# A change to a kernel

A Trainium2 kernel in raw Bass. Each change is traced through the code before it is run; then its result is given, and at the end why.

## The inputs

From the reference program:

~~~python
D_MODEL = 1024
BATCH = 1
SEQ = 1024
DEPTH = 1
DEC_BATCH = 8
DEC_SEQ = 1
PAST_LEN = 4096
PAGE_SIZE = 128
R_HEADS = 8
R_HEAD = 64
D_R = R_HEADS * R_HEAD
W_LORA = 64
A_LORA = 64
D_SHIFT = 3 * D_R + W_LORA + A_LORA
RWKV_SPLITS = (D_R, 2 * D_R, 3 * D_R, 3 * D_R + W_LORA)
RWKV_GN_EPS = 64e-5
N_HEADS = 8
N_KV = 2
HEAD_DIM = 64
D_N = N_HEADS * HEAD_DIM
D_KV = N_KV * HEAD_DIM
CMP_LEN = 32
CMP_STRIDE = 16
CMP_RATIO = CMP_LEN // CMP_STRIDE
SEL_BLOCK = 64
SEL_RATIO = SEL_BLOCK // CMP_STRIDE
N_SELECT = 16
WINDOW = 512
Q_BLOCK = 128
N_BRANCH = 3
P_DIM = 256
NORM_EPS = 1e-6
IN_SIZES = (D_SHIFT, D_R, D_N, D_KV, D_KV, D_KV, D_KV, D_KV, D_KV, N_BRANCH * N_HEADS, D_N, 2 * D_MODEL)
IN_SPLITS = tuple(int(c) for c in np.cumsum(IN_SIZES)[:-1])
D_IN = sum(IN_SIZES)
kernel_name = 'hybrid_rwkv7_nsa_decode_step'
~~~

The reference program's inputs, by name, type and shape:

~~~text
x_prompt: float32 [1, 1024, 1024]
x_sample: float32 [8, 1, 1024]
cache_k_cmp: float32 [1, 320, 128, 2, 64]
cache_v_cmp: float32 [1, 320, 128, 2, 64]
cache_k_sel: float32 [1, 320, 128, 2, 64]
cache_v_sel: float32 [1, 320, 128, 2, 64]
cache_k_win: float32 [1, 8, 512, 2, 64]
cache_v_win: float32 [1, 8, 512, 2, 64]
state_wkv: float32 [1, 8, 8, 64, 64]
state_shift: float32 [1, 8, 1664]
page_table: int32 [8, 32]
p_prompt: float32 [1, 1, 1024, 256]
p_sample: float32 [1, 8, 1, 256]
norm_g: float32 [1, 1024]
w_in: float32 [1, 1024, 6040]
rwkv_mu: float32 [1, 1664]
rwkv_w0: float32 [1, 512]
rwkv_wB: float32 [1, 64, 512]
rwkv_a0: float32 [1, 512]
rwkv_aB: float32 [1, 64, 512]
rwkv_k_k: float32 [1, 512]
rwkv_k_a: float32 [1, 512]
rwkv_r_k: float32 [1, 8, 64]
rwkv_ln_w: float32 [1, 512]
rwkv_ln_b: float32 [1, 512]
cmp_w1: float32 [1, 2, 2, 16, 64, 64]
cmp_b1: float32 [1, 2, 64]
cmp_w2: float32 [1, 2, 64, 64]
proj_r: float32 [1, 512, 1024]
proj_n: float32 [1, 512, 1024]
w_out: float32 [1, 1024, 1024]
w_pe: float32 [1, 256, 1024]
pe_norm_g: float32 [1, 1024]
w_pg: float32 [1, 1024, 1024]
final_norm_g: float32 [1024]
~~~

## The kernel

This version passes the check below. Parts that the changes do not touch are left out, as marked.

~~~python
from contextlib import ExitStack
import concourse.bass as bass
from concourse import mybir
F32 = mybir.dt.float32
I32 = mybir.dt.int32
ALU = mybir.AluOpType
ACT = mybir.ActivationFunctionType
AX = mybir.AxisListType
P = 128
D = 1024
KC = D // P
NP = 1024
# ... lines 13 to 425 left out
                nc.scalar.activation(sd[0:m, i:i + 1], ss[0:m, i:i + 1], ACT.Sqrt, bias=eps[0:m], scale=1.0 / D).then_inc(rooted, 1)
                if i >= 2:
                    turned_out(i - 2)
            for i in (NT - 1, NT):
                turned_out(i)
            for u, (n, g) in enumerate(order):
                act.wait_ge(summed, u + 1)
                nc.scalar.activation(k.zT[:, Z_TILES[n], g * CG:(g + 1) * CG], k.ps[:, u % 6, 0:CG], ACT.Copy).then_inc(copied, 1)
                if g == 2:
                    act.wait_ge(copied, u + 1)
                    if n == Z_FIRST + 2:
                        act.wait_ge(mixed, 1)
                        nc.scalar.activation(k.zT[0:HD, ZT - 1, :], k.zT[0:HD, ZT - 1, :], ACT.Tanh).then_inc(lora_in, 1)
                    nc.scalar.activation(zlast[:, Z_TILES[n], :], k.zT[:, Z_TILES[n], NP - 1:TT], ACT.Copy).then_inc(saved, 1)
            act.wait_ge(last_t, 1)
            for b in range(4):
                n = min(4, ZT - 4 * b) * P
                nc.scalar.activation(k.last_rows[:, b * 512:b * 512 + n], k.ps[0:NB + 1, b, 0:n],
                                     ACT.Copy).then_inc(last_o, 1)
            act.wait_ge(lora_in, 1)
        @block.vector
        def _(dve):
            dve.wait_ge(zeroed, 5)
            nc.vector.memset(k.bdones[0:HD, 0:HD], 1.0).then_inc(made, 1)
            nc.vector.memset(k.bdones[HD:P, HD:P], 1.0).then_inc(made, 1)
            dve.wait_ge(vec_t, 1)
            nc.vector.tensor_copy(k.vec[:], k.ps[:, 0, 0:NV]).then_inc(vec_o, 1)
            def turned_out(i):
                m = tokens(i)
                dve.wait_ge(turned, 2 * i + 2)
                for c in range(4):
                    last = nc.vector.tensor_scalar(k.xnT[:, 4 + c, i * P:i * P + m], k.ps[:, 7, c * P:c * P + m],
                                                   k.vec[:, V_NG + 4 + c:V_NG + 5 + c], None, ALU.mult)
                last.then_inc(out_v, 1)
            dve.wait_ge(vec_o, 1)
            for i in range(NT + 1):
                m = tokens(i)
                dve.wait_ge(rooted, i + 1)
                nc.vector.reciprocal(sd[0:m, i:i + 1], sd[0:m, i:i + 1]).then_inc(rs_done, 1)
                dve.wait_ge(rs_done, i + 1)
                nc.vector.tensor_scalar(xt[0:m, i, :], xt[0:m, i, :], sd[0:m, i:i + 1], None, ALU.mult).then_inc(normed, 1)
                if i:
                    turned_out(i - 1)
            turned_out(NT)
            nc.vector.tensor_scalar(k.omka[:], k.vec[:, V_KA:V_KA + NPAIR], -1.0, 1.0, ALU.mult, ALU.add).then_inc(vec_o, 1)
            dve.wait_ge(made, 2)
            nc.vector.tensor_scalar(k.bd64[:], k.bdones[:], 1.0 / HD, None, ALU.mult).then_inc(vec_o, 1)
            for p in range(NPAIR):
                nc.vector.tensor_scalar(k.bdrk[:, p, :], k.bdones[:], k.vec[:, V_RK + p:V_RK + p + 1], None,
                                        ALU.mult).then_inc(vec_o, 1)
            dve.wait_ge(st_t, 1)
            nc.vector.tensor_copy(st[:], k.ps[:, 7, 0:ZT * NB].rearrange("p (a b) -> p a b", b=NB)).then_inc(st_o, 1)
            for n, t in enumerate(Z_TILES):
                dve.wait_ge(saved, n + 1)
                dve.wait_ge(diffed, 3 * n + 3)
                nc.vector.scalar_tensor_tensor(out=k.zT[:, t, :], in0=d[:, n % ring, :],
                                               scalar=k.vec[:, V_MU + t:V_MU + t + 1], in1=k.zT[:, t, :],
                                               op0=ALU.mult, op1=ALU.add).then_inc(mixed, 1)
LEVELS = (2, 4, 8, 16, 32)
NU = 2 * NPAIR
HT = NP // 2
SIDE_TILES = 3 * NPAIR
# ... lines 488 to 496 stand in the diff
def load_side(sp, w, sems, w_rows, i):
    at = 0
    for first, width in side_columns(i // 3)[i % 3]:
        sp.dma_start(w[:, i % 2, :, at:at + width], w_rows[:, :, first:first + width]).then_inc(sems[i % 2], 16)
        at += width
def side_landed(i):
    return 16 * sum(len(side_columns(n // 3)[n % 3]) for n in range(i % 2, i + 1, 2))
def side_at(m, slot):
    early = SIDE_EARLY[-1]
    if m < 0:
        return SIDE_EARLY[slot]
    if m == 0:
        return early + sum(SIDE_FIRST[:slot])
    before = early + sum(SIDE_FIRST) + (m - 1) * sum(SIDE_SLOTS)
    n = before + sum((SIDE_LAST if m == NU else SIDE_SLOTS)[:slot])
    return SIDE_TOTAL if m == NU and slot == len(SIDE_LAST) else n
def rwkv_prompt(nc, k, x, o):
    with Stage(nc) as ctx:
        w, s = Named(), Named()
        def sb(name, shape):
            return ctx.enter_context(nc.sbuf_tensor(name, shape, F32))
        w.lora, w.side = k.lora, k.side_w
        w.sw, w.aa, w.ksq, w.kk, w.ba, w.kp, w.rk, w.cs, w.ei, w.en, w.ex = (sb(f"rw_{n}", [P, HT]) for n in (
            "sw", "aa", "ksq", "kk", "ba", "kp", "rk", "cs", "ei", "en", "ex"))
        w.rn, w.rs = sb("rw_rn", [P, 8]), sb("rw_rs", [P, 8])
        w.ends = sb("rw_ends", [P, 2, 8])
        w.RA, w.BK = sb("rw_RA", [P, 2, 2, 8, HD]), sb("rw_BK", [P, 2, 2, 8, HD])
        w.bon, w.oT = sb("rw_bonus", [P, 2, HT]), sb("rw_oT", [P, 2, HT])
        w.xc, w.sq = sb("rw_xc", [P, HT]), sb("rw_sq", [P, HT])
        w.Lm, w.Lb = sb("rw_Lm", [P, 2, 4, HD]), sb("rw_Lb", [P, 2, 8, HD])
        w.Gbr, w.Gka, w.Gkr = (sb(f"rw_{n}", [P, 2, 4, HD]) for n in ("Gbr", "Gka", "Gkr"))
        w.AY, w.WQ = sb("rw_AY", [P, 2, 4, 2, HD]), sb("rw_WQ", [P, 2, 4, 2, HD])
        w.V, w.B, w.K = (sb(f"rw_{n}", [P, 2, 4, HD]) for n in ("V", "B", "K"))
        w.X, w.XT, w.T1 = (sb(f"rw_{n}", [P, 8, HD]) for n in ("X", "XT", "T1"))
        w.MT, w.Ns, w.Rs = (t[:].rearrange("p (e c) n -> p e c n", e=2) for t in (w.X, w.XT, w.T1))
        w.SC = sb("rw_SC", [P, 17, HD])
        w.s_kxk, w.s_ksq, w.s_kps, w.s_rn = (sb(f"rw_s_{n}", [P, NPAIR, NB]) for n in ("kxk", "ksq", "kps", "rn"))
        w.s_wa = sb("rw_s_wa", [P, 2, NPAIR, NB])
        (s.lw, s.la, s.ssq, s.rnb, s.bonp, s.mean, s.varp, s.rsb) = (ctx.sem(f"rw_{n}_ps") for n in (
            "lora_w", "lora_a", "sumsq", "rnorm", "bonus", "mean", "var", "rstd"))
        (s.l, s.u, s.gk, s.ta, s.tv, s.tb, s.tk, s.y, s.t, s.xtp, s.x, s.wq, s.mn, s.mnr, s.step, s.o, s.st, s.side) = (
            ctx.sem(f"rw_{n}_ps") for n in ("l", "u", "gk", "ta", "tv", "tb", "tk", "y", "t", "xt", "x", "wq", "mn", "mnr", "step", "o",
                                            "state", "side"))
        (s.sgw, s.sga, s.ksqd, s.eid, s.end, s.endsd, s.exd, s.sqd, s.rnroot, s.rsroot) = (ctx.sem(f"rw_{n}_done") for n in (
            "sig_w", "sig_a", "k_squared", "ei", "en", "ends", "ex", "o_squared", "k_root", "o_root"))
        (s.a_out, s.v_out, s.b_out, s.k_out, s.y_out, s.xt_out, s.wq_out, s.o_out, s.side_out) = (
            ctx.sem(f"rw_{n}_out") for n in ("a", "v", "b", "k", "y", "xt", "wq", "o", "side"))
        (s.scan, s.kps, s.rnmax, s.rnd, s.kkd, s.ra1, s.bk1, s.bk0, s.bond, s.cent, s.vard, s.rsd, s.xnd, s.gnd, s.gno) = (
            ctx.sem(f"rw_{n}_done") for n in ("scan", "k_scale", "rn_max", "rn", "kk", "ra1", "bk1", "bk0", "bonus", "centred",
                                              "variance", "rs", "xn", "gn_scaled", "gn_gated"))
        (s.lm, s.xu, s.gbr, s.x0, s.gka, s.t_out, s.x_out, s.mnr_out, s.s_out, s.st_out) = (
            ctx.sem(f"rw_{n}_out") for n in ("lm", "xu", "gbr", "x0", "gk", "t1", "x", "mnr", "s", "st"))
        s.cx, s.kpd, s.rkd, s.bad, s.ra0, s.lb = (ctx.sem(f"rw_{n}_done") for n in ("cx", "kp", "rk", "ba", "ra0", "lb"))
        s.s_lora, s.s_ssq, s.s_bon, s.s_sig, s.s_root, s.s_act, s.s_dve = (ctx.sem(f"rw_s_{n}") for n in (
            "lora_ps", "sumsq_ps", "bonus_ps", "sigmoid", "root", "kept", "order"))
        block = ctx.enter_context(nc.Block())
        def half(q):
            return slice(q * HD, (q + 1) * HD)
        def tok(m):
            return slice(m % 2 * HT, (m % 2 + 1) * HT)
        def r_of(m):
            return k.zT[:, m // 2, tok(m)]
# ... lines 559 to 580 left out
        def _(sp):
            w_rows = x.w_in[0].rearrange("(c p) n -> p c n", p=P)
            for i in range(2, SIDE_TILES):
                sp.wait_ge(s.side, 3 * (i - 1))
                load_side(sp, w.side, k.in_side, w_rows, i)
# ... lines 586 to 589 left out
        def _(pe):
            def side(m, slot):
                for i in range(side_at(m, slot), side_at(m, slot + 1)):
                    g, c = i // KC, i % KC
                    t = g // 3
                    if g % 3 == 0 and c == 0:
                        pe.wait_ge(k.in_side[t % 2], side_landed(t))
                    if c == 0 and g >= 2:
                        pe.wait_ge(s.side_out, g - 1)
                    ins = nc.tensor.matmul(k.ps[:, SIDE_BANKS[g % 2], 0:CG], w.side[:, t % 2, c, :],
                                           k.xnT[:, c, g % 3 * CG:(g % 3 + 1) * CG], start=(c == 0), stop=(c == KC - 1))
                    if c == KC - 1:
                        ins.then_inc(s.side, 1)
# ... lines 603 to 690 left out
            side(-1, 0)
            sample_sumsq()
            side(-1, 1)
            k_norm(0)
            side(-1, 2)
            lora(1)
            bonus(0)
            side(-1, 3)
            for m in range(NU):
                z, first, after = m % 2, m % 2 * 8, m + 1 < NU
                side(m, 0)
# ... lines 702 to 713 left out
                        last = nc.tensor.matmul(k.ps[half(1 - e), 3, 256 + cp * HD:256 + (cp + 1) * HD], w.RA[hq, z, 1, c, :],
                                                w.BK[hq, z, 0, c, :], start=True, stop=True)
                last.then_inc(s.l, 1)
                if m:
                    pe.wait_ge(s.s_out, 8 * m + (m - 1) // 2 + 1)
                if m and z == 0:
                    pe.wait_ge(s.st_out, m // 2)
                if m == 0:
                    pe.wait_ge(s.bond, 1)
                for hq, he, q, e, cp, c in chunks():
                    if q:
                        for n, h in enumerate((he, half(1 - e))):
                            last = nc.tensor.matmul(k.ps[h, 1, cp * P + n * HD:cp * P + (n + 1) * HD], w.BK[hq, z, 0, c, :],
                                                    w.RA[hq, z, n, c, :], start=True, stop=True)
                    else:
                        last = nc.tensor.matmul(k.ps[he, 0, cp * P:(cp + 1) * P], w.BK[hq, z, 0, c, :], w.RA[hq, z, :, c, :],
                                                start=True, stop=True)
                last.then_inc(s.u, 1)
                side(m, 1)
                if after:
                    pe.wait_ge(s.sgw, m + 2)
                    pe.wait_ge(s.sga, m + 2)
                pe.wait_ge(s.x0, m + 1)
                for hq, he, q, e, cp, c in chunks():
                    last = nc.tensor.matmul(k.ps[he, 4 + q, cp * P:(cp + 1) * P], w.BK[hq, z, 1, c, :], w.RA[hq, z, :, c, :],
                                            start=True, stop=True)
                last.then_inc(s.gk, 1)
                for hq, he, q, e, cp, c in chunks():
                    last = nc.tensor.matmul(k.ps[half(e ^ q), 2 + q, cp * HD:(cp + 1) * HD], w.RA[hq, z, 1, c, :],
                                            k.ident[hq, hq], start=True, stop=True)
                last.then_inc(s.ta, 1)
                for n in range(5):
                    lv = 5 * m + n
                    if n == 0:
                        pe.wait_ge(s.gbr, m + 1)
                    pe.wait_ge(s.lb, lv + 1)
                    pe.wait_ge(s.xt_out, 6 * m + n + 1)
                    for q, e, cp, h, f, i in crossed(n):
                        last = nc.tensor.matmul(k.ps[half(h), f, i * HD:(i + 1) * HD], w.Lb[half(e ^ q), n % 2, q * 4 + cp, :],
                                                w.XT[half(e ^ q), t_slot(max(n - 1, 0), q, cp), :], start=True, stop=True)
                    last.then_inc(s.t, 1)
                    if n == 1:
                        pe.wait_ge(s.a_out, m + 1)
                        for cp in range(4):
                            last = nc.tensor.transpose(k.ps[:, 3, cp * P:(cp + 1) * P],
                                                       k.zT[:, 8 + m // 2, z * HT + cp * P:z * HT + (cp + 1) * P], k.ident[:])
                        last.then_inc(s.tv, 1)
                    elif n == 2:
                        pe.wait_ge(s.gka, m + 1)
                        pe.wait_ge(s.v_out, m + 1)
                        for hq, he, q, e, cp, c in chunks():
                            last = nc.tensor.matmul(k.ps[half(e ^ q), 2 + q, cp * HD:(cp + 1) * HD], w.Gka[he, q, cp, :],
                                                    w.V[he, q, cp, :], start=True, stop=True)
                        last.then_inc(s.y, 1)
                    elif n == 3:
                        pe.wait_ge(s.y_out, m + 1)
                        for cp in range(4):
                            last = nc.tensor.transpose(k.ps[:, 3, cp * P:(cp + 1) * P], w.BK[:, z, 0, 2 * cp:2 * cp + 2, :],
                                                       k.ident[:])
                        last.then_inc(s.tb, 1)
                    elif n == 4:
                        for cp in range(4):
# ... lines 776 to 781 stand in the diff
                    elif n == 2 and m:
# ... lines 783 to 789 stand in the diff
                    for q, e, cp, h, f, i in crossed(n):
                        last = nc.tensor.matmul(k.ps[half(e ^ q), f, 256 + i * HD:256 + (i + 1) * HD],
                                                w.X[half(h), x_slot(n, q, cp), :], w.T1[half(h), t_slot(n, q, cp), :],
                                                start=True, stop=True)
                    last.then_inc(s.xtp, 1)
                    side(m, 2 * n + 3)
                    if n == 4 and after:
                        k_norm(m + 1)
                    if n < 4:
                        if n == 0:
                            pe.wait_ge(s.gka, m + 1)
                        elif m:
                            pe.wait_ge((s.cent, s.vard, s.xnd)[n - 1], m)
                        for hq, he, q, e, cp, c in chunks():
                            f = cp & 1 if n % 2 else q
                            d = q ^ cp & 1
                            h, j = half(e ^ q ^ f), q * 2 + cp // 2
                            last = nc.tensor.matmul(k.ps[half(e ^ q ^ f ^ d), 4 + d, j * HD:(j + 1) * HD],
                                                    w.T1[h, t_slot(n, q, cp), :], w.X[h, x_slot(n, q, cp), :],
                                                    start=True, stop=True)
                        last.then_inc(s.x, 1)
                pe.wait_ge(s.xt_out, 6 * m + 6)
                pe.wait_ge(s.b_out, m + 1)
                pe.wait_ge(s.k_out, m + 1)
                for hq, he, q, e, cp, c in chunks():
                    last = nc.tensor.matmul(k.ps[he, 2 + q, cp * P:(cp + 1) * P], w.XT[half(e ^ q), t_slot(4, q, cp), :],
                                            w.AY[half(e ^ q), q, cp, :, :], start=True, stop=True)
                last.then_inc(s.wq, 1)
                side(m, 12)
                if after:
                    bonus(m + 1)
                if m == 0:
                    sample_bonus()
                pe.wait_ge(s.wq_out, 2 * (m + 1))
                for hq, he, q, e, cp, c in chunks():
                    nc.tensor.matmul(k.ps[hq, e, cp * HD:(cp + 1) * HD], w.WQ[he, q, cp, 0, :], w.B[he, q, cp, :],
                                     start=True, stop=True)
                for cp in range(4):
                    for n, (lhs, rhs) in enumerate(((w.B[:], w.WQ[:, :, :, 1, :]), (w.K[:], w.V[:]))):
                        for q in range(2):
                            for e in range(2):
                                last = nc.tensor.matmul(k.ps[half(q), e, 256 + cp * HD:256 + (cp + 1) * HD],
                                                        lhs[half(e), q, cp, :], rhs[half(e), q, cp, :], start=(n == 0),
                                                        stop=(n == 1))
                last.then_inc(s.mn, 1)
                side(m, 13)
                for hq, he, q, e, cp, c in chunks():
                    nc.tensor.matmul(k.ps[hq, 2 + e, 256 + cp * HD:256 + (cp + 1) * HD], w.WQ[he, q, cp, 0, :],
                                     w.Gbr[he, q, cp, :], start=True, stop=True)
                for cp in range(4):
                    for n, (lhs, rhs) in enumerate(((w.WQ[:, :, :, 1, :], w.Gbr[:]), (w.V[:], w.Gkr[:]))):
                        for q in range(2):
                            for e in range(2):
                                last = nc.tensor.matmul(k.ps[half(q), 2 + e, cp * HD:(cp + 1) * HD],
                                                        lhs[half(e), q, cp, :], rhs[half(e), q, cp, :],
                                                        start=(n == 0 and cp == 0), stop=False, skip_group_check=True)
                last.then_inc(s.mnr, 1)
                side(m, 14)
                pe.wait_ge(s.mnr_out, 3 * m + 2)
                for c in range(8):
                    pe.wait_ge(s.s_out, 8 * m + m // 2 + 1 + c)
                    for q in range(2):
                        last = nc.tensor.matmul(k.ps[half(q), 0, c * HD:(c + 1) * HD], w.MT[half(q), c % 2, c // 2, :],
                                                w.SC[half(q), first + c, :], start=True, stop=True)
                    last.then_inc(s.step, 1)
                    side(m, 15 + c)
                    if c == 4 and m + 2 < NU:
                        lora(m + 2)
                pe.wait_ge(s.mnr_out, 3 * (m + 1))
                for c in range(8):
                    for q in range(2):
                        last = nc.tensor.matmul(k.ps[half(q), 2 + c % 2, c // 2 * HD:(c // 2 + 1) * HD],
                                                w.SC[half(q), first + c, :], w.Rs[half(q), c % 2, c // 2, :],
                                                start=False, stop=(c >= 6), skip_group_check=True)
                last.then_inc(s.o, 1)
                if z:
                    pe.wait_ge(s.s_out, 8 * (m + 1) + m // 2 + 1)
                    nc.tensor.transpose(k.ps[0:HD, 1, 0:P], w.SC[:, 16, :], k.ident[:]).then_inc(s.st, 1)
            side(NU, 0)
            mean(NU - 1)
            side(NU, 1)
# ... lines 871 to 876 stand in the diff
            def side_copies(m, slot):
                for g in range(copied[0], side_at(m, slot + 1) // KC):
                    p, t, c = g // 9, g // 3 % 3, g % 3
                    act.wait_ge(s.side, g + 1)
                    if c == 0 and t == 0:
                        act.wait_ge(s.kkd, 2 * p + 2)
                        act.wait_ge(s.rkd, 2 * p + 2)
                        act.wait_ge(s.s_dve, 11)
                    elif c == 0 and t == 1:
                        act.wait_ge(s.ra0, 2 * p + 2)
                    elif c == 0:
                        act.wait_ge(s.bond, 2 * p + 2)
                        act.wait_ge(s.tv, 2 * p + 2)
                        act.wait_ge(s.s_dve, 12)
                    nc.scalar.activation(k.zT[:, (4, 0, 8)[t] + p, c * CG:(c + 1) * CG], k.ps[:, SIDE_BANKS[g % 2], 0:CG],
                                         ACT.Identity if t == 2 else ACT.Silu,
                                         scale=k.tab["q_scale"][:, p:p + 1] if t == 2 else 1.0).then_inc(s.side_out, 1)
                    copied[0] = g + 1
            def k_square(m):
                if m:
                    act.wait_ge(s.ssq, m)
                nc.scalar.activation(w.ksq[:], k_of(m), ACT.Square, scale=col(V_KK, m)).then_inc(s.ksqd, 1)
            def sig_w(m):
                act.wait_ge(s.lw, m + 1)
                if m:
                    act.wait_ge(s.cx, m)
                nc.scalar.activation(w.sw[:], k.ps[:, lora_banks(m)[0], :], ACT.Sigmoid, bias=col(V_W0, m)).then_inc(s.sgw, 1)
            def sig_a(m):
                act.wait_ge(s.la, m + 1)
                if m:
                    act.wait_ge(s.bad, m)
                nc.scalar.activation(w.aa[:], k.ps[:, lora_banks(m)[1], :], ACT.Sigmoid, bias=col(V_A0, m)).then_inc(s.sga, 1)
            def decays(m):
                act.wait_ge(s.scan, m + 1)
                if m:
                    act.wait_ge(s.ra0, m)
                    act.wait_ge(s.bk0, m)
                if m >= 2:
                    act.wait_ge(s.s_out, 8 * (m - 1) + (m - 2) // 2 + 1)
                nc.scalar.activation(w.ei[:], w.cs[:], ACT.Exp, scale=-KAPPA).then_inc(s.eid, 1)
                nc.scalar.activation(w.en[:], w.cs[:], ACT.Exp, scale=KAPPA).then_inc(s.end, 1)
                nc.scalar.activation(w.ends[:, m % 2, :], w.cs[:, HD - 1:HT:HD], ACT.Exp, scale=-KAPPA).then_inc(s.endsd, 1)
            def decay_before(m):
                act.wait_ge(s.cx, m + 1)
                nc.scalar.activation(w.ex[:], w.ex[:], ACT.Exp, scale=-KAPPA).then_inc(s.exd, 1)
            def k_root(m):
                act.wait_ge(s.ssq, m + 1)
                if m:
                    act.wait_ge(s.rnb, m)
                nc.scalar.activation(w.rn[:].rearrange("p (q i) -> p q i", q=2), small(), ACT.Sqrt).then_inc(s.rnroot, 1)
            def o_square(m):
                act.wait_ge(s.cent, m + 1)
                if m:
                    act.wait_ge(s.varp, m)
                nc.scalar.activation(w.sq[:], w.xc[:], ACT.Square).then_inc(s.sqd, 1)
            def o_root(m):
                act.wait_ge(s.vard, m + 1)
                nc.scalar.activation(w.rs[:], w.rs[:], ACT.Sqrt).then_inc(s.rsroot, 1)
            def turned(dst, bank):
                return nc.scalar.activation(dst, k.ps[:, bank, :].rearrange("p (c q n) -> p q c n", c=4, q=2), ACT.Copy)
            def inverse(m, n):
                act.wait_ge(s.xtp, 5 * m + n + 1)
# ... lines 939 to 949 left out
            sig_a(1)
            act.wait_ge(s.s_dve, 1)
            nc.scalar.activation(w.s_wa[:], w.s_wa[:], ACT.Sigmoid).then_inc(s.s_sig, 1)
            for m in range(NU):
                after = m + 1 < NU
                if after:
                    decays(m + 1)
                    decay_before(m + 1)
                    k_square(m + 1)
                if m == 0:
                    act.wait_ge(s.s_sig, 1)
                    nc.scalar.activation(k.svT[:, 1].rearrange("p b a -> p a b"), w.s_wa[:, 0], ACT.Exp, scale=-KAPPA
                                         ).then_inc(s.s_act, 1)
                    for n, at in ((0, 0), (3, 8)):
                        nc.scalar.activation(k.svT[:, n].rearrange("p b a -> p a b"), z_s[:, at:at + NPAIR, :], ACT.Copy
                                             ).then_inc(s.s_act, 1)
                if m:
                    side_copies(m, 1)
                act.wait_ge(s.ta, m + 1)
                nc.scalar.activation(w.AY[:, :, :, 0, :], k.ps[:, 2:4, 0:256].rearrange("p q (c n) -> p q c n", n=HD),
                                     ACT.Copy).then_inc(s.a_out, 1)
                inverse(m, 0)
                if m:
                    side_copies(m, 2)
                act.wait_ge(s.tv, m + 1)
                turned(w.V[:], 3).then_inc(s.v_out, 1)
                inverse(m, 1)
                if m:
                    o_square(m - 1)
                    side_copies(m, 4)
                act.wait_ge(s.y, m + 1)
                nc.scalar.activation(w.AY[:, :, :, 1, :], k.ps[:, 2:4, 0:256].rearrange("p q (c n) -> p q c n", n=HD),
                                     ACT.Copy).then_inc(s.y_out, 1)
                inverse(m, 2)
                if m:
                    o_root(m - 1)
                    side_copies(m, 6)
                act.wait_ge(s.tb, m + 1)
                turned(w.B[:], 3).then_inc(s.b_out, 1)
                inverse(m, 3)
                if m:
                    side_copies(m, 8)
                act.wait_ge(s.tk, m + 1)
                turned(w.K[:], 2).then_inc(s.k_out, 1)
                if after:
                    k_root(m + 1)
                inverse(m, 4)
                act.wait_ge(s.wq, m + 1)
                nc.scalar.activation(w.WQ[:, 0].rearrange("p c a n -> p (c a n)"), k.ps[:, 2, :], ACT.Copy).then_inc(s.wq_out, 1)
                side_copies(m, 12)
                side_copies(m, 17)
                side_copies(m, 19)
                if m + 2 < NU:
                    sig_w(m + 2)
                    sig_a(m + 2)
                side_copies(m, 22)
                act.wait_ge(s.o, m + 1)
                if m >= 2:
                    act.wait_ge(s.cent, m - 1)
                nc.scalar.activation(w.oT[:, m % 2, :].rearrange("p (c e n) -> p e c n", e=2, n=HD),
                                     k.ps[:, 2:4, 0:256].rearrange("p e (c n) -> p e c n", n=HD), ACT.Copy).then_inc(s.o_out, 1)
            side_copies(NU, 0)
# ... lines 1012 to 1018 stand in the diff
                pool.wait_ge(s.scan, m + 1)
                if m:
                    pool.wait_ge(s.ra1, m)
                nc.gpsimd.tensor_tensor(w.ex[:], w.cs[:], w.sw[:], ALU.subtract).then_inc(s.cx, 1)
            def keys(m):
                pool.wait_ge(s.kps, m + 1)
                nc.gpsimd.tensor_tensor(w.kp[:], w.kp[:], k_of(m), ALU.mult).then_inc(s.kpd, 1)
            def r_keys(m):
                pool.wait_ge(s.kpd, m + 1)
                if m:
                    pool.wait_ge(s.bonp, m)
                nc.gpsimd.tensor_tensor(w.rk[:], w.kp[:], r_of(m), ALU.mult).then_inc(s.rkd, 1)
            def removal(m):
                pool.wait_ge(s.kkd, m + 1)
                if m:
                    pool.wait_ge(s.bk0, m)
                nc.gpsimd.tensor_tensor(w.ba[:], w.kk[:], w.aa[:], ALU.mult).then_inc(s.bad, 1)
            def r_decayed(m):
                pool.wait_ge(s.eid, m + 1)
                if m >= 2:
                    pool.wait_ge(s.tk, m - 1)
                    pool.wait_ge(s.mnr_out, 3 * (m - 1))
                nc.gpsimd.tensor_tensor(w.RA[:, m % 2, 0, :, :], chunked(r_of(m)), chunked(w.ei[:]), ALU.mult).then_inc(s.ra0, 1)
            def level(m, n):
                lv = 5 * m + n
                if n == 0:
                    pool.wait_ge(s.lm, m + 1)
                if lv >= 2:
                    pool.wait_ge(s.t, lv - 1)
                nc.gpsimd.tensor_tensor(w.Lb[:, n % 2], w.Lm[:].rearrange("p q c n -> p (q c) n"),
                                        bc(k.tab["level_mask"][:, n + 1, :], 1, 8), ALU.mult).then_inc(s.lb, 1)
            c_before(0)
            keys(0)
            r_keys(0)
            r_decayed(0)
            removal(0)
            c_before(1)
            for m in range(NU):
                after = m + 1 < NU
                level(m, 0)
                level(m, 1)
                if after:
                    r_decayed(m + 1)
                level(m, 2)
                if after:
                    keys(m + 1)
                    r_keys(m + 1)
                level(m, 3)
                level(m, 4)
                if after:
                    removal(m + 1)
                if m + 2 < NU:
                    c_before(m + 2)
        @block.vector
        def _(dve):
            idb = bc(k.tab["ident2"][:], 1, 8)
            lt, le = k.tab["gmask"][:, HD:P], k.tab["gmask"][:, 0:HD]
            def scan(m):
                dve.wait_ge(s.sgw, m + 1)
                if m:
                    dve.wait_ge(s.endsd, m)
                    dve.wait_ge(s.cx, m)
# ... lines 1081 to 1158 left out
            def sample_keys():
                dve.wait_ge(s.s_root, 1)
                order(nc.vector.tensor_scalar(w.s_rn[:], w.s_rn[:], 1e-12, None, ALU.max))
                order(nc.vector.reciprocal(w.s_rn[:], w.s_rn[:]))
                order(nc.vector.tensor_tensor(kept(4), w.s_kxk[:], w.s_rn[:], ALU.mult))
            def sample_gates():
                dve.wait_ge(s.s_sig, 1)
                order(nc.vector.tensor_tensor(kept(5), kept(4), w.s_wa[:, 1], ALU.mult))
                order(nc.vector.tensor_tensor(w.s_kps[:], w.s_wa[:, 1], vb(V_KA), ALU.mult))
                order(nc.vector.tensor_tensor(w.s_kps[:], w.s_kps[:], bc(k.omka[:], 2, NB), ALU.add))
                order(nc.vector.tensor_tensor(kept(2), w.s_kps[:], z_s[:, 4:8, :], ALU.mult))
                nc.vector.tensor_tensor(w.s_ksq[:], kept(2), z_s[:, 0:4, :], ALU.mult).then_inc(s.s_dve, 1)
                order.n += 1
            scan(0)
            sample_squares()
            k_scale(0)
            k_recip(0)
            k_normed(0)
            k_grown(0)
            a_decayed(0)
            b_grown(0)
            bonus(0)
            scan(1)
            k_scale(1)
            for m in range(NU):
                z, after = m % 2, m + 1 < NU
                if z == 0:
                    if m:
                        dve.wait_ge(s.st, m // 2)
                    nc.vector.memset(w.SC[:, 0, :], 0.0).then_inc(s.s_out, 1)
                dve.wait_ge(s.l, m + 1)
                if m:
                    dve.wait_ge(s.lb, 5 * m)
                straight = k.ps[:, 2:5, :].rearrange("p b n -> p (b n)").rearrange("p (q n) -> p q n", q=2)[:, :, 0:256]
                nc.vector.tensor_tensor(w.Lm[:], straight.rearrange("p q (c n) -> p q c n", n=HD),
                                        over(k.tab["lower"][:], 2, 4), ALU.mult).then_inc(s.lm, 1)
                if m:
                    dve.wait_ge(s.xtp, 5 * m)
                nc.vector.tensor_tensor(w.X[:].rearrange("p (q c) n -> p q c n", q=2),
                                        k.ps[:, 2:4, 0:256].rearrange("p q (c n) -> p q c n", n=HD),
                                        over(k.tab["level_mask"][:, 0, :], 2, 4), ALU.mult).then_inc(s.x0, 1)
                dve.wait_ge(s.u, m + 1)
                gu = k.ps[:, 0:2, :].rearrange("p q (c a n) -> p (q c) a n", a=2, n=HD)
                nc.vector.tensor_tensor(w.XT[:], gu[:, :, 1, :], bc(k.tab["upper1"][:], 1, 8), ALU.mult).then_inc(s.xu, 1)
                nc.vector.tensor_tensor(w.Gbr[:].rearrange("p q c n -> p (q c) n"), gu[:, :, 0, :], bc(le, 1, 8),
                                        ALU.mult).then_inc(s.gbr, 1)
                dve.wait_ge(s.xu, m + 1)
                nc.vector.tensor_tensor(w.XT[:], w.XT[:], idb, ALU.add).then_inc(s.xt_out, 1)
                dve.wait_ge(s.x0, m + 1)
                nc.vector.tensor_tensor(w.X[:], w.X[:], idb, ALU.add).then_inc(s.x_out, 1)
                for n in range(5):
                    lv = 5 * m + n
                    dve.wait_ge(s.t, lv + 1)
                    nc.vector.tensor_tensor(w.T1[:].rearrange("p (q c) n -> p q c n", q=2),
                                            k.ps[:, 0:2, 0:256].rearrange("p q (c n) -> p q c n", n=HD),
                                            over(k.tab["ident2"][:], 2, 4), ALU.add).then_inc(s.t_out, 1)
                    if n == 0:
                        dve.wait_ge(s.gk, m + 1)
                        gk = k.ps[:, 4:6, :].rearrange("p q (c a n) -> p (q c) a n", a=2, n=HD)
                        nc.vector.tensor_tensor(w.Gka[:].rearrange("p q c n -> p (q c) n"), gk[:, :, 1, :], bc(lt, 1, 8), ALU.mult)
                        nc.vector.tensor_tensor(w.Gkr[:].rearrange("p q c n -> p (q c) n"), gk[:, :, 0, :], bc(le, 1, 8),
                                                ALU.mult).then_inc(s.gka, 1)
                    if n == 1 and m:
                        centre(m - 1)
                    elif n == 2 and m:
                        var_eps(m - 1)
                    elif n == 3 and m:
                        o_normed(m - 1)
# ... lines 1227 to 1240 stand in the diff
                        k_normed(m + 1)
                dve.wait_ge(s.wq, m + 1)
                nc.vector.tensor_copy(w.WQ[:, 1].rearrange("p c a n -> p (c a n)"), k.ps[:, 3, :]).then_inc(s.wq_out, 1)
                if after:
                    a_decayed(m + 1)
                    b_grown(m + 1)
                if m == 0:
                    dve.wait_ge(s.s_bon, 1)
                    nc.vector.tensor_tensor(k.bon_s[:], k.ps[:, 4, 0:NPAIR * NB].rearrange("p (a b) -> p a b", b=NB), z_s[:, 8:12, :],
                                            ALU.mult).then_inc(s.s_dve, 1)
                dve.wait_ge(s.mn, m + 1)
                dve.wait_ge(s.endsd, m + 1)
                def evens(lo):
                    return k.ps[:, 0:2, lo:lo + 256].rearrange("p e (c n) -> p e c n", n=HD)
                nc.vector.tensor_tensor(w.MT, evens(0), over(k.tab["ident2"][:], 2, 4), ALU.add).then_inc(s.mnr_out, 1)
                nc.vector.tensor_tensor(w.Ns, evens(256), bc(w.ends[:, z, :].rearrange("p (c e) -> p e c", e=2), 3, HD),
                                        ALU.mult).then_inc(s.mnr_out, 1)
                dve.wait_ge(s.mnr_out, 3 * m + 2)
                for c in range(8):
                    dve.wait_ge(s.step, 8 * m + c + 1)
                    nc.vector.scalar_tensor_tensor(out=w.SC[:, z * 8 + c + 1, :], in0=k.ps[:, 0, c * HD:(c + 1) * HD],
                                                   scalar=w.ends[:, z, c:c + 1], in1=w.Ns[:, c % 2, c // 2, :], op0=ALU.mult,
                                                   op1=ALU.add).then_inc(s.s_out, 1)
                    if c == 0:
                        dve.wait_ge(s.mnr, m + 1)
                        nc.vector.tensor_tensor(w.Rs, k.ps[:, 2:4, 256:512].rearrange("p e (c n) -> p e c n", n=HD),
                                                w.RA[:, z, 0, :, :].rearrange("p (c e) n -> p e c n", e=2),
                                                ALU.add).then_inc(s.mnr_out, 1)
                    if c == 1 and m:
                        o_scaled(m - 1)
                    if c == 2 and after:
                        bonus(m + 1)
                    if c == 4 and m:
                        o_gated(m - 1)
                if m + 2 < NU:
                    scan(m + 2)
                if z:
                    dve.wait_ge(s.st, m // 2 + 1)
                    nc.vector.tensor_copy(k.wkv[:, m - 1:m + 1, :], k.ps[0:HD, 1, 0:P].rearrange("p (q n) -> p q n", n=HD)
                                          ).then_inc(s.st_out, 1)
                if m + 2 < NU:
                    k_scale(m + 2)
            centre(NU - 1)
            var_eps(NU - 1)
            o_recip(NU - 1)
            o_normed(NU - 1)
            o_scaled(NU - 1)
            o_gated(NU - 1)
def turn_rows(nc, k):
    slots = (0, 1, 2, 4)
    with Stage(nc) as ctx:
        turned, out_a, out_v, gated = ctx.sem("rows_turned"), ctx.sem("rows_by_act"), ctx.sem("rows_by_dve"), ctx.sem("gates")
        block = ctx.enter_context(nc.Block())
        @block.tensor
        def _(pe):
            for u in range(8):
                n, h = u // 2, u % 2
                if u >= 4:
                    pe.wait_ge(out_v if u % 2 else out_a, (u - 4) // 2 + 1)
                for i in range(4):
                    last = nc.tensor.transpose(k.ps[:, u % 4, i * P:(i + 1) * P],
                                               k.kvtok[:, 4 * h + i, slots[n] * P:(slots[n] + 1) * P], k.ident[:])
# ... lines 1303 to 1678 left out
        NU = len(units)
# ... lines 1680 to 2588 left out
def hybrid_trunk(nc, tables, ins, outs):
# ... lines 2590 to 2598 left out
    with ExitStack() as ctx:
# ... lines 2600 to 2642 left out
        k.cw1 = cmp_w.enter_context(nc.sbuf_tensor("cmp_w1", [P, 2, 16, 2, HD], F32, side="right"))
        k.cw2 = cmp_w.enter_context(nc.sbuf_tensor("cmp_w2", [HD, 2, HD], F32, side="right"))
# ... lines 2645 to 2657 left out
        with ExitStack() as sa:
# ... lines 2659 to 2669 left out
            k.mT = ctx.enter_context(nc.sbuf_tensor("mT", [P, KC, TT], F32, side="right"))
            k.ring_k = ctx.enter_context(nc.sbuf_tensor("ring_k", [P, 4, 8 * P], F32, side="right"))
# ... lines 2672 to 2675 left out
        k.w_out = ctx.enter_context(nc.sbuf_tensor("w_out", [P, KC, D], F32, side="right"))
# ... lines 2677 to 2712 left out
~~~

## The check

Each version is built for the chip and then run in the instruction-level simulator with its race detector on. The run must end, and the outputs must be finite and agree with the reference within bounds. A version can fail by a data race, a semaphore race, a deadlock, NaN or inf, wrong values, a read of memory that it has not written, or a refusal by the build. The simulator fills memory that was never written with NaN and refuses most reads of bytes that still belong to an earlier tile.

## Change 1, to the kernel above

~~~diff
--- before.py
+++ after.py
@@ -488,9 +488,9 @@
 SIDE_TOTAL = 3 * SIDE_TILES * KC
 SIDE_BANKS = (6, 7)
 SIDE_EARLY = (0, 4, 6, 8, 10)
-SIDE_FIRST = (0, 0, 1, 0, 1, 0, 1, 0, 1, 0, 1, 1, 0, 2, 1, 2, 2, 2, 2, 2, 2, 2, 2)
-SIDE_SLOTS = (3, 1, 1, 0, 1, 1, 1, 1, 1, 1, 1, 1, 2, 2, 1, 2, 2, 2, 2, 2, 2, 2, 2)
-SIDE_LAST = (5, 5, 5)
+SIDE_FIRST = (0, 0, 2, 0, 0, 0, 0, 2, 0, 0, 0, 2, 0, 2, 0, 2, 2, 2, 2, 2, 2, 2, 1)
+SIDE_SLOTS = (2, 2, 2, 0, 0, 2, 0, 2, 2, 0, 0, 2, 2, 2, 0, 2, 2, 2, 2, 2, 2, 2, 2)
+SIDE_LAST = (5, 4, 4, 4)
 def side_columns(p):
     return (((OFF_ZGN + p * HD, HD), (OFF_ZGN + (p + 4) * HD, HD)), ((OFF_ZGR + p * P, P),),
             ((OFF_Q + p * HD, HD), (OFF_Q + (p + 4) * HD, HD)))
@@ -776,6 +776,8 @@
                             last = nc.tensor.transpose(k.ps[:, 2, cp * P:(cp + 1) * P], w.BK[:, z, 1, 2 * cp:2 * cp + 2, :],
                                                        k.ident[:])
                         last.then_inc(s.tk, 1)
+                    if n == 0:
+                        side(m, 2)
                     pe.wait_ge(s.x_out, lv + 1)
                     if n == 1 and m:
                         mean(m - 1)
@@ -783,7 +785,8 @@
                         variance(m - 1)
                     elif n == 4 and after:
                         k_sumsq(m + 1)
-                    side(m, 2 * n + 2)
+                    if n:
+                        side(m, 2 * n + 2)
                     if n == 3 and m:
                         rstd(m - 1)
                     pe.wait_ge(s.t_out, lv + 1)
@@ -871,6 +874,7 @@
             variance(NU - 1)
             side(NU, 2)
             rstd(NU - 1)
+            side(NU, 3)
         @block.scalar
         def _(act):
             copied = [0]
@@ -1012,7 +1016,7 @@
             o_square(NU - 1)
             side_copies(NU, 1)
             o_root(NU - 1)
-            side_copies(NU, 2)
+            side_copies(NU, 3)
         @block.gpsimd
         def _(pool):
             def c_before(m):
@@ -1227,14 +1231,14 @@
                     elif n == 4 and after:
                         k_grown(m + 1)
                         k_recip(m + 1)
+                    if m == 0 and n == 2:
+                        sample_keys()
+                    if m == 0 and n == 3:
+                        sample_gates()
                     if n < 4:
                         dve.wait_ge(s.x, 4 * m + n + 1)
                         nc.vector.tensor_copy(w.X[:].rearrange("p (q c) n -> p q (c n)", q=2), k.ps[:, 4:6, 0:256]
                                               ).then_inc(s.x_out, 1)
-                    if m == 0 and n == 0:
-                        sample_keys()
-                    if m == 0 and n == 1:
-                        sample_gates()
                     if n == 2 and m:
                         o_recip(m - 1)
                     if n == 4 and after:
~~~

### Trace

1. Hunks in diff order.
- Hunk 1: `SIDE_FIRST`, `SIDE_SLOTS` and `SIDE_LAST` get new counts. This sets how many side matmuls (banks 6 and 7, semaphores `s.side` and `s.side_out`) run in each PE slot and which groups each `side_copies` call takes.
- Hunks 2 and 3: on PE, `side(m, 2)` moves ahead of `pe.wait_ge(s.x_out, lv + 1)` for `n == 0`; the later call is guarded by `if n:`.
- Hunk 4: PE gains `side(NU, 3)` after `rstd(NU - 1)`.
- Hunk 5: the last ACT call becomes `side_copies(NU, 3)`.
- Hunk 6: on DVE, `sample_keys()` and `sample_gates()` move from after the X copy at n = 0 and 1 to before it at n = 2 and 3 (m = 0; `w.s_rn`, `w.s_kps`, `w.s_ksq`, `kept(...)`, `s.s_dve`).

2. Totals. NPAIR is 4 (`range(4)` heads pairs, 512/128), so SIDE_TILES = 12, SIDE_TOTAL = 3·12·8 = 288 and NU = 8. The new FIRST sums to 8 + 15 = 23, SLOTS to 18 + 16 = 34, and LAST to 17. Then 10 + 23 + 7·34 = 271, and 271 + 17 = 288. The old sums were 25, 34 and 15, also giving 288. FIRST and SLOTS each have 23 entries, matching slots 0..22. No index is skipped or repeated: side(7,22) ends at 271 and side(8,0) begins there.

3. Is every slot called once? For n = 0, slot 2 is called in the early place and suppressed in the later one. For n = 1..4, slots 4, 6, 8 and 10 remain, and the odd slots 3..11 follow `s.xtp`. LAST has four entries and PE calls slots 0..3. `side_at(8, 4)` meets `slot == len(SIDE_LAST)` and returns 288, so the final ACT call takes whatever is left of the 36 groups. Every matmul is issued and every group copied.

4. Can PE and ACT block each other? A group g ≥ 2 starts after `pe.wait_ge(s.side_out, g - 1)`, meaning group g−2 is copied. ACT's copies sit at fixed places: (m,1) before the `s.ta` wait; (m,2), (m,4), (m,6), (m,8) after `inverse(m,0..3)`, whose `s.xtp` comes after PE slots 2, 4, 6, 8; (m,12), (m,17), (m,19) after `s.wq`; (m,22) after `sig_w(m+2)` and `sig_a(m+2)`, which need `lora` at c = 4. So a copy at (m,2) can serve only PE slot 3 onward, and so on.

5. Trip m = 0. The count after slot 2 is 12, slot 7 is 14, slot 11 is 16, slot 13 is 18, slot 17 is 24, slot 21 is 32 and slot 22 is 33.
- Groups 0 and 1 are complete by slot 11. `side_copies(0,12)` sees 16//8 = 2 and copies both.
- Group 2 starts in slot 13 and needs one copy; PE already waited for `s.wq_out`, and ACT's next item is that copy.
- Group 3 (slot 18) needs two copies, both from (0,12).
- Group 4 (i = 32, slot 22) needs group 2, copied at (0,17), ahead of the sigmoids. No cycle here.

6. Trip m = 1, base 33. Offsets after slots 0, 1, 2, 5, 7, 8, 11, 12, 13 are 2, 4, 6, 8, 10, 12, 14, 16, 18; then slots 15..22 climb 20..34.
- Group 5 (slot 5) needs group 3, copied at (0,22).
- Group 6 (slot 12) needs group 4, which ends in slot 5 and is copied at (1,6).
- Group 7 (slot 17) needs group 5, copied at (1,12).
- Group 8 (slot 21) needs group 6, copied at (1,17). That copy waits for `s.tv` ≥ 2, posted at n = 1 of this same trip, so it is met.

7. Trip m = 2, base 67, the first where the moved slot starts a group. Slot 2 issues i = 71 and 72; group 9 starts at 72 and needs eight copies. Group 7 ended in slot 21 of m = 1 and is taken at (1,22), since 67//8 = 8. ACT reaches that copy before anything in m = 2, so the earlier position is not blocked. Group 8 ends at 71 and is copied at (2,2), whose `s.xtp` follows slot 2. Group 10 starts in slot 11, later than that. Group 11 (slot 16) needs group 9, copied at (2,12) with `s.kkd` and `s.rkd` ≥ 4; `k_normed(3)` at DVE n = 4 and `r_keys(3)` on the pool queue both belong to m = 2 and precede this point.

8. Trips m = 3 and 4.
- Base 101: group 13 (slot 1) needs 11, copied at (2,22); group 14 (slot 8) needs 12, ended in slot 1 and copied at (3,1); group 15 (slot 15) needs 13, copied at (3,8); group 16 (slot 19) needs 14, copied at (3,17).
- Base 135: group 17 (slot 0) needs 15, copied at (3,19) with `s.tv` ≥ 4; group 18 (slot 7) needs 16, copied at (4,1); group 19 (slot 13) needs 17, copied at (4,8); group 20 (slot 18) needs 18, copied at (4,17) with `s.kkd` ≥ 6 from this trip.

9. Trips 5, 6 and 7 have bases 169, 203 and 237, the same remainders mod 8 as trips 1, 2 and 3. Checks at the pair boundaries: group 26 in slot 2 of m = 6 needs 24, copied at (5,22) after `s.tv` ≥ 6; group 27 ends in slot 16 of m = 6 and is copied at (6,17) with `s.kkd` ≥ 8 from `k_normed(7)`; group 30 is copied at (7,8) with `s.ra0` ≥ 8. All have producers already past.

10. Tail. Slot 0 runs 271..275: it completes group 33 and starts 34, which needs 32, copied at (7,19). Slot 1 finishes 34 at 279. Slot 2 starts 35 and needs 33, copied by `side_copies(8,0)`, 276//8 = 34. `side_copies(8,1)` needs only slot 1, ahead of the variance PE work, and stands before `o_root`. `side_copies(8,3)` needs slot 3, after `rstd`; nothing on PE waits for it. The tail ends cleanly.

11. Does the moved `side(m, 2)` race? It writes only banks 6 and 7 from `w.side` and `k.xnT`. The bank is free because of the `s.side_out` wait, and the weights are covered by `k.in_side`. The `s.x_out` wait still precedes the matmuls that read `w.X`. The Trainium skill calls two engines in one bank and quadrant a collision; ACT reads the other bank of the pair. Helper banks such as `lora_banks` are in left-out lines; side groups stay open across those helpers in the passing code too, and the mod 8 phase already varied over trips.

12. Could changed copy times overwrite `k.zT` too soon? Each copy waits by its own p and t, not by slot: `s.kkd`, `s.rkd` and `s.s_dve` ≥ 11 before k, `s.ra0` before r, `s.bond`, `s.tv` and `s.s_dve` ≥ 12 before v. Timing cannot outrun these.

13. Moved sample work. `sample_keys` waits for `s.s_root` and `sample_gates` for `s.s_sig`; the second is posted before ACT's loop, and the first has no place in the printed loop, so it lies in the left-out prelude. Their relative order and `order` numbering are unchanged, and both stay before the `s_bon` increment that follows `s.wq`. ACT's `s.s_dve` ≥ 11 at (0,12) and PE's `sample_bonus` after slot 12 come after n = 3, and DVE reaches them without waiting on either. `sample_bonus`'s own wait is left out, but the count sequence it sees is the same. Operands are unchanged, so legality is untouched.

14. Weighing: sums agree, each group start finds its copy already reachable, and overwrites are guarded by counts. The riskiest new access is group 9's first matmul in the moved slot 2 of m = 2, closed by `pe.wait_ge(s.side_out, g - 1)` with the copy at (1,22). The forecast is a pass, with small doubt from the unprinted helpers.

Verdict before the run: it passes the check (chance of passing: 90 in 100).

### Result

The version passed the check. It also gave the right result on a Trainium2 chip.

## Why change 1 passed

A near version deadlocked:

~~~text
DeadlockException: Deadlock detected!
simulate(): machine quiescent with 42 timeline(s) still parked — deadlock:
  core 0 I-1155: parked on SemWait { wait: SyncWait { sync_type: semaphore, id: 135, ant_name: Some("rw_side_ps"), wait_mode: sem_ge_imm, wait_value: Some(12), wait_reg: None }, receive_overhead_ns: 0 }
  core 0 I-2932: parked on SemWait { wait: SyncWait { sync_type: semaphore, id: 158, ant_name: Some("rw_rn_done"), wait_mode: sem_ge_imm, wait_value: Some(4), wait_reg: None }, receive_overhead_ns: 29 }
[cut]
~~~

From that version to this one:

~~~diff
--- before.py
+++ after.py
@@ -489,7 +489,7 @@
 SIDE_BANKS = (6, 7)
 SIDE_EARLY = (0, 4, 6, 8, 10)
-SIDE_FIRST = (0, 0, 2, 0, 0, 0, 0, 2, 0, 0, 0, 2, 0, 2, 1, 2, 2, 2, 2, 2, 2, 2, 2)
+SIDE_FIRST = (0, 0, 2, 0, 0, 0, 0, 2, 0, 0, 0, 2, 0, 2, 0, 2, 2, 2, 2, 2, 2, 2, 1)
 SIDE_SLOTS = (2, 2, 2, 0, 0, 2, 0, 2, 2, 0, 0, 2, 2, 2, 0, 2, 2, 2, 2, 2, 2, 2, 2)
-SIDE_LAST = (4, 4, 3, 4)
+SIDE_LAST = (5, 4, 4, 4)
 def side_columns(p):
     return (((OFF_ZGN + p * HD, HD), (OFF_ZGN + (p + 4) * HD, HD)), ((OFF_ZGR + p * P, P),),
~~~

The place most easily broken is the copy of group 9. `side_copies` has it wait for `s.kkd` ≥ 4, since `act.wait_ge(s.kkd, 2 * p + 2)` takes p = 1. That count comes from `k_normed(3)` in trip m = 2, which depends on ACT's own `k_root(m + 1)`, issued after `side_copies(m, 8)`. The copy must therefore fall in a later call.

The new `SIDE_FIRST` sums to 23, so trip 2 begins at 10 + 23 + 34 = 67. After slot 8 the count is 79, and 79 // 8 = 9 leaves group 9 out. It ends in slot 11 and is copied at `side_copies(2, 12)`, behind `k_root(3)`.

The near version's `SIDE_FIRST` sums to 25, so trip 2 begins at 69. Slot 8 gives 81, group 9 enters `side_copies(2, 8)`, and ACT waits for a key norm that needs its own later root.

The message fits. The `rw_rn_done` wait for 4 is likely `k_norm(3)` on PE. The `rw_side_ps` wait for 12 is likely SP at i = 5, a victim: PE would stand after slot 11 at 83 matmuls, 10 groups. ACT's own parked line is cut. The rule comes from the printed waits and call order; the bodies of `k_recip` and `k_normed`, which tie `s.kkd` to `k_root`, are left out.

The trace in hindsight. The forecast was right.

Step 7 decided it: it put group 9's copy at (2,12), with `s.kkd` ≥ 4 already reachable. It did not say that `k_root(3)` on ACT stands between (2,8) and (2,12), nor that slot 8 stops at 79, one matmul short of the fault. Step 14 ranked group 9's first matmul as riskiest; the near run points to its copy instead. Step 5 left out group 0's `s.kkd` ≥ 2 wait, whose `k_root(1)` ACT issues before (0,12).

Step 11 rested on left-out helpers, and step 13 guessed where `s.s_root` is posted. The pass settles both for the simulator, and the reported chip run gave the right result.

To carry over. When slot counts of interleaved work change, recompute which copy call receives each finished group, and check that no wait in that call depends on an instruction the same engine issues later.
